# A change to a kernel

A Trainium2 kernel in raw Bass. Each change is traced through the code before it is run; then its result is given, and at the end why.

## The inputs

From the reference program:

~~~python
D_MODEL = 1024
BATCH = 1
SEQ = 1024
DEPTH = 1
CHUNK = 64
Q_BLOCK = 128
MEM_LEN = 256
NORM_EPS = 1e-6
MIX_WIDTH = D_MODEL
MLA_WIDTH = MIX_WIDTH // 2
RWKV_WIDTH = MIX_WIDTH - MLA_WIDTH
MLA_HEADS = 8
MLA_V_DIM = MLA_WIDTH // MLA_HEADS
MLA_NOPE_DIM = MLA_V_DIM
MLA_ROPE_DIM = MLA_NOPE_DIM // 2
MLA_Q_RANK = 3 * D_MODEL // 16
MLA_KV_RANK = D_MODEL // 8
ROPE_THETA = 10000.0
RWKV_HEAD = 64
RWKV_HEADS = RWKV_WIDTH // RWKV_HEAD
DECAY_RANK = 32
ICL_RANK = 32
GATE_RANK = 96
VRES_RANK = 32
GN_EPS = 64e-5
CA_HEADS = 4
CA_HEAD_DIM = D_MODEL // CA_HEADS
D_FF = 4 * D_MODEL
MLA_COLS = MLA_Q_RANK + MLA_KV_RANK + MLA_ROPE_DIM
RWKV_COLS0 = 3 * RWKV_WIDTH + DECAY_RANK + ICL_RANK + GATE_RANK
RWKV_COLS = RWKV_COLS0 + VRES_RANK
IN_COLS0 = MLA_COLS + RWKV_COLS0
IN_COLS = MLA_COLS + RWKV_COLS
kernel_name = "hybrid_mla_rwkv7_stream_encoder"
~~~

The reference program's inputs, by name, type and shape:

~~~text
x: float32 [1, 1024, 1024]
mem: float32 [1, 256, 1024]
positions: int32 [1, 1024]
mix_norm: float32 [1, 1024]
w_in_first: float32 [1024, 2048]
w_in_rest: float32 [0, 1024, 2080]
shift_mu_first: float32 [1696]
shift_mu_rest: float32 [0, 1728]
mla_q_norm: float32 [1, 192]
mla_w_uq: float32 [1, 192, 768]
mla_kv_norm: float32 [1, 128]
mla_w_ukv: float32 [1, 128, 1024]
mla_out_norm: float32 [1, 512]
rwkv_w0: float32 [1, 512]
rwkv_w2: float32 [1, 32, 512]
rwkv_a0: float32 [1, 512]
rwkv_a2: float32 [1, 32, 512]
rwkv_g2: float32 [1, 96, 512]
rwkv_v0: float32 [0, 512]
rwkv_v2: float32 [0, 32, 512]
rwkv_k_k: float32 [1, 512]
rwkv_k_a: float32 [1, 512]
rwkv_r_k: float32 [1, 8, 64]
rwkv_ln_w: float32 [1, 512]
rwkv_ln_b: float32 [1, 512]
w_out: float32 [1, 1024, 1024]
ca_norm: float32 [1, 1024]
mem_norm: float32 [1024]
ca_wq: float32 [1, 1024, 1024]
ca_wkv: float32 [1, 1024, 2048]
ca_wo: float32 [1, 1024, 1024]
mlp_norm: float32 [1, 1024]
mlp_w_up: float32 [1, 1024, 4096]
mlp_w_down: float32 [1, 4096, 1024]
final_norm: float32 [1024]
~~~

## The kernel

This version passes the check below. Parts that the changes do not touch are left out, as marked.

~~~python
from contextlib import ExitStack
import math
import numpy as np
import concourse.bass as bass
from concourse import mybir
F32 = mybir.dt.float32
F32R = mybir.dt.float32r
I32 = mybir.dt.int32
ACT = mybir.ActivationFunctionType
ALU = mybir.AluOpType
AX_X = mybir.AxisListType.X
P = 128
D = 1024
S = 1024
KT = D // P
NW = S // P
HALF = 512
MEM = 256
# ... lines 19 to 21 left out
BLK = 16
# ... lines 23 to 25 left out
MLA_HEADS = 8
PAIRS = 4
CA_HEADS = 4
QR, KVR, ROPE = 192, 128, 32
# ... lines 30 to 36 left out
V_MIX, V_CA, V_MLP, V_FIN, V_MEM, V_MU = 0, 8, 16, 24, 32, 40
# ... lines 38 to 42 left out
C_HO, C_ONE, C_INV, C_SGN, C_NH, C_PI2, C_EM, C_EP = 1920, 1922, 1923, 1924, 1925, 1941, 1942, 1943
# ... lines 44 to 50 stand in the diff
    part, free = i[:, None], i[None, :]
# ... lines 52 to 63 left out
    half = ROPE // 2
# ... lines 65 to 84 left out
        self.sem, self.names, self.n = semaphore, names, len(names)
# ... lines 86 to 88 left out
    def at(self, name, turn=0):
        return (turn + 1) * self.n + self.pos[name]
# ... lines 91 to 94 left out
def build(nc, x_t, mem_t, pos, wall, vecs, con_d, headw, wv_d, lora_d, out_t):
# ... lines 96 to 117 stand in the diff
        vech = sb("vech", [P, 12])
# ... lines 119 to 124 stand in the diff
        def two(b):
            return PS[:, b:b + 2, :].rearrange("p a n -> p (a n)")
# ... lines 127 to 132 stand in the diff
        mK = hs_[:, 2048:3072]
# ... lines 134 to 179 left out
        rST = tmp[:, :, :].rearrange("p a (c h n) -> p (a c) h n", h=2, n=HD)
# ... lines 181 to 202 stand in the diff
        a_stored, a_blocks_loaded, x_blocks_stored = sem("a_stored"), sem("a_blocks_loaded"), sem("x_blocks_stored")
        xx_loaded = [sem(f"xx_loaded{g}") for g in range(NW // 2)]
# ... lines 205 to 213 stand in the diff
        sq_ready = sem("sq_ready")
# ... lines 215 to 230 stand in the diff
                                            "var1", "var", "rstd", "one", "csc", "css", "kr1", "kr2", "kr",
# ... lines 232 to 234 left out
        M_PE = Steps(sem("mla_pe"), ["q", "k", "s0", "s1", "t0"]
# ... lines 236 to 244 left out
        MO_DVE = Steps(sem("mla_out_dve"), ["var", "rstd", "norm", "out"])
# ... lines 246 to 292 left out
        dve_names += ["yc0", "yc1", "var", "yn0", "yn1", "yl", "yb", "out0", "out"]
# ... lines 294 to 300 stand in the diff
                                             ([f"s{g + 1}"] if g < 7 else []) + [f"t{g}"]
                                             + ([f"o{g // 2 - 1}"] if g in (2, 4, 6) else [])] + ["o3"])
        C_ACT = Steps(sem("ca_act"), [x for g in range(8) for x in
# ... lines 304 to 333 stand in the diff
            for k in (1, 2):
                sp.dma_start(matrices[k], zeros).then_inc(zeros_stored, 16)
            with sp.Fori(0, PAIRS) as p:
                sp.wait_ge(R_PE.sem, R_PE.at("lg1", p - 1))
                sp.dma_start(lora, lora_d[bass.ds(p, 1)].rearrange("a p n -> (a p) n")).then_inc(lora_loaded, 16)
                sp.wait_ge(M_PE.sem, M_PE.at("k", 2 * p - 1))
                sp.dma_start(headw_sb, headw[bass.ds(p, 1)].rearrange("a p n -> (a p) n")).then_inc(headw_loaded, 16)
# ... lines 341 to 348 left out
                sp.wait_ge(M_PE.sem, M_PE.at("o7", 2 * p))
                nc.sync.sem_inc(sp_turn, 1)
                sp.wait_ge(x_blocks_stored, 32 * (p + 1))
                for w in range(NW):
                    for k in range(2):
                        sp.dma_start(rXX[w][:, k], window_in_dram(1 + k, w)).then_inc(xx_loaded[w // 2], 16)
            sp.wait_ge(R_DVE.sem, R_DVE.at("out", PAIRS - 1))
# ... lines 356 to 388 stand in the diff
# ... lines 389 to 398 left out
                pool.wait_ge(R_DVE.sem, R_DVE.at("kt", p))
# ... lines 400 to 413 left out
# ... lines 414 to 425 stand in the diff
                        pool.wait_ge(acc_free, U_O + 2)
                    pool.wait_ge(C_PE.sem, C_PE.at(f"o{2 * a + 1}", i - 1))
                    nc.gpsimd.sem_inc(pool_turn, 1)
                    for k in range(2):
                        nc.gpsimd.tensor_copy(cQh[a][:, k, :], cQ[:, bass.ds(4 * i + (2 * a + k), 1), :].rearrange(
                            "p a t -> p (a t)")).then_inc(ca_stage, 1)
# ... lines 432 to 459 stand in the diff
                    last = nc.tensor.matmul(PS[:, 4, w:w + 1], ssum[:, win(w)], con[:, C_ONE:C_ONE + 1],
# ... lines 461 to 463 left out
                for w in range(NW):
                    last = nc.tensor.matmul(PS[:, 5 + w // 4, P * (w % 4):P * (w % 4) + P],
# ... lines 466 to 476 stand in the diff
                nc.tensor.matmul(PS[:, half, :], con[96:P, C_E1:C_E1 + P], proj[96:P, T_GK, hs], start=True, stop=True)
                last = nc.tensor.matmul(PS[:, 2 + half, :], con[96:P, C_E2:C_E2 + P], proj[96:P, T_GK, hs],
# ... lines 479 to 507 left out
            with pe.Fori(0, PAIRS) as p:
                def halves(k):
                    return slice(HALF * k, HALF * k + HALF)
                def head(hd, between):
# ... lines 512 to 542 left out
                    def turn(q):
# ... lines 544 to 801 left out
                last.then_inc(MO_PE.sem, MO_PE.one("turn"))
            pe.wait_ge(mm_dve, 8)
# ... lines 804 to 806 left out
            pe.wait_ge(mm_dve, 10)
            for w in range(2):
# ... lines 809 to 843 stand in the diff
# ... lines 844 to 846 left out
                    if g >= 2:
                        pe.wait_ge(C_ACT.sem, C_ACT.at(f"e{g - 2}", i))
                    else:
                        pe.wait_ge(C_ACT.sem, C_ACT.at(f"e{g + 6}", i - 1))
# ... lines 851 to 857 left out
                def cturn(g):
                    pe.wait_ge(C_DVE.sem, C_DVE.at(f"p{g}", i))
                    if g >= 2:
                        pe.wait_ge(C_DVE.sem, C_DVE.at(f"c{g - 2}", i))
                    else:
                        pe.wait_ge(C_DVE.sem, C_DVE.at(f"c{g + 6}", i - 1))
                    for k in range(2):
                        for w in range(2):
                            last = nc.tensor.transpose(PS[:, 6 + g % 2, win(2 * k + w)], cP[g % 2][:, w, win(k)], ident)
                    last.then_inc(C_PE.sem, C_PE.one(f"t{g}"))
# ... lines 868 to 876 stand in the diff
                                                    cPT[o % 2][:, k, :], start=(k == 0), stop=(k == 1))
                    last.then_inc(C_PE.sem, C_PE.one(f"o{o}"))
                cscores(0)
                for g in range(8):
# ... lines 881 to 883 left out
                    if g in (2, 4, 6):
# ... lines 885 to 900 stand in the diff
        def _(act):
            for st in (M_ACT, MO_ACT, R_ACT, C_ACT):
                nc.scalar.sem_inc(st.sem, st.n)
            def square(i, src):
                nc.scalar.activation(tmp[:, i % 2, :], src, ACT.Square).then_inc(sq_ready, 1)
# ... lines 906 to 924 stand in the diff
# ... lines 925 to 927 left out
            nc.scalar.activation(mCos, mT[1], ACT.Sin, bias=con[:, C_PI2:C_PI2 + 1], scale=-1.0).then_inc(
# ... lines 929 to 937 left out
            with act.Fori(0, PAIRS) as p:
# ... lines 939 to 970 left out
                def during_first(q):
                    if q == "qk":
                        for k in range(2):
                            act.wait_ge(R_PE.sem, R_PE.at(f"lw{k}", p))
                            nc.scalar.sem_inc(act_turn, 1)
                            nc.scalar.activation(rT1[:, halves(k)], PS[:, 7, :], ACT.Tanh, bias=par(0),
                                                 scale=0.5).then_inc(R_ACT.sem, R_ACT.one(f"tw{k}"))
                    if q == 0:
                        for k in range(2):
                            act.wait_ge(R_PE.sem, R_PE.at(f"la{k}", p))
                            nc.scalar.sem_inc(act_turn, 1)
                            nc.scalar.activation(rK[:, halves(k)], PS[:, 7, :], ACT.Tanh, bias=par(4),
                                                 scale=0.5).then_inc(R_ACT.sem, R_ACT.one(f"ta{k}"))
# ... lines 984 to 1041 left out
                        nc.scalar.activation(rT1, rY, ACT.Square).then_inc(R_ACT.sem, R_ACT.one("ysq"))
# ... lines 1043 to 1103 stand in the diff
                    if g >= 2:
# ... lines 1105 to 1107 left out
                    for w in range(2):
                        c = 2 * g + w
                        e = nc.scalar.activation(cP[g % 2][:, w, :], PS[:, 4 + g % 2, MEM * w:MEM * w + MEM], ACT.Exp,
                                                 bias=cBias[:, c:c + 1], scale=CA_SCALE, accum_out=cSum[:, c:c + 1])
                    e.then_inc(C_ACT.sem, C_ACT.one(f"e{g}"))
# ... lines 1113 to 1134 stand in the diff
            nc.vector.sem_inc(acc_free, 2)
            nc.vector.sem_inc(hid_ready, 2)
            for st in (M_DVE, MO_DVE, R_DVE, C_DVE):
                nc.vector.sem_inc(st.sem, st.n)
            def norm(n):
                dve.wait_ge(nsum_ready, n + 1)
                nc.vector.tensor_scalar(small[:, 0:8], PS[:, 4, 0:NW], 1.0 / D, EPS, ALU.mult, ALU.add).then_inc(
# ... lines 1142 to 1162 stand in the diff
                    nc.vector.tensor_copy(ssum[:, :], tmp[:, 0, :]).then_inc(sq_added, 1)
                else:
                    dve.wait_ge(sq_added, kt)
                    nc.vector.tensor_tensor(ssum[:, :], ssum[:, :], tmp[:, kt % 2, :], ALU.add).then_inc(sq_added, 1)
            dve.wait_ge(vec_loaded, 16)
            nc.vector.tensor_scalar(omu[:, :], vec[:, V_MU:V_MU + 16], -1.0, 1.0, ALU.mult, ALU.add).then_inc(vec_made, 1)
# ... lines 1169 to 1182 stand in the diff
                                                   ALU.mult, ALU.add).then_inc(acc_free, 1)
# ... lines 1184 to 1238 left out
            with dve.Fori(0, PAIRS) as p:
# ... lines 1240 to 1345 left out
                        r(nc.vector.tensor_tensor(rK, rT1, rWi, ALU.mult), "kt")
# ... lines 1347 to 1360 left out
                def substitute(columns):
                    for j in columns:
                        shape = [P, BLK - 1 - j, j + 1]
# ... lines 1364 to 1447 left out
                def mo(ins, name):
                    ins.then_inc(MO_DVE.sem, MO_DVE.one(name))
                    dve.wait_ge(MO_DVE.sem, MO_DVE.at(name, p))
# ... lines 1451 to 1455 left out
                mo(nc.vector.tensor_tensor(o_all, o_all, mSt.rearrange("p (a n) -> p a n", n=1).broadcast_to(
# ... lines 1457 to 1481 stand in the diff
            dve.wait_ge(mm_pe, 1)
            nc.vector.tensor_scalar(small[:, 32:34], PS[:, 4, 0:2], 1.0 / D, EPS, ALU.mult, ALU.add).then_inc(mm_dve, 1)
            dve.wait_ge(mm_act, 2)
# ... lines 1485 to 1515 stand in the diff
                def own(name):
                    dve.wait_ge(C_DVE.sem, C_DVE.at(name, i))
# ... lines 1518 to 1524 left out
                def normalise(g):
                    cols = slice(2 * g, 2 * g + 2)
                    dve.wait_ge(C_ACT.sem, C_ACT.at(f"e{g}", i))
# ... lines 1528 to 1531 left out
                def copy_cpt(g):
                    dve.wait_ge(C_PE.sem, C_PE.at(f"t{g}", i))
# ... lines 1534 to 1545 stand in the diff
                    if g < 7:
# ... lines 1547 to 1584 stand in the diff
                nc.vector.scalar_tensor_tensor(proj[:, kt, :], H[:, kt, :], vec[:, V_FIN + kt:V_FIN + kt + 1], two(5),
# ... lines 1586 to 1600 left out
    at = mla + 3 * rw
# ... lines 1602 to 1641 left out
def kernel(**inputs):
# ... lines 1643 to 1646 left out
    for name, a in layout(**inputs).items():
        a = np.ascontiguousarray(a)
        arrays[f"in_{name}_dram"] = a
        args.append(nc.dram_tensor(f"in_{name}_dram", a.shape, mybir.dt.from_np(a.dtype), kind="ExternalInput").ap())
    args.append(nc.dram_tensor("out_0_dram", (KT, P, S), F32, kind="ExternalOutput").ap())
# ... lines 1652 to 1654 left out
~~~

## The check

Each version is built for the chip and then run in the instruction-level simulator with its race detector on. The run must end, and the outputs must be finite and agree with the reference within bounds. A version can fail by a data race, a semaphore race, a deadlock, NaN or inf, wrong values, a read of memory that it has not written, or a refusal by the build. The simulator fills memory that was never written with NaN and refuses most reads of bytes that still belong to an earlier tile.

## Change 1, to the kernel above

~~~diff
--- before.py
+++ after.py
@@ -44,7 +44,7 @@
 NCON = 1944
 U_IN, U_OUT, U_MK, U_MV, U_Q, U_O, U_MLP = 0, 16, 24, 32, 40, 48, 56
 UNITS = U_MLP + 64
-MEM_UNITS = U_Q - U_MK
+RING = 4
 def constants():
     c = np.zeros((P, NCON), np.float32)
     i = np.arange(P)
@@ -96,22 +96,13 @@
     with ExitStack() as ctx:
         def sb(name, shape, dt=F32):
             return ctx.enter_context(nc.sbuf_tensor(name, shape, dt))
-        def overlay(*specs):
-            made, size = [], 0
-            for name, shape, dt in specs:
-                with nc.sbuf_tensor(name, shape, dt) as t:
-                    made.append(t)
-                size = max(size, int(np.prod(shape[1:])))
-            sb(specs[0][0] + "_place", [P, size])
-            return made
         def sem(name):
             return ctx.enter_context(nc.semaphore(name))
-        xn, sa = overlay(("xn", [P, KT, 2, S], F32R), ("sa", [P, 16384], F32))
-        proj, hid, sbx, memr = overlay(("proj", [P, 16, S], F32), ("hid", [P, KT, 2, S], F32R),
-                                       ("sbx", [P, 16384], F32), ("memr", [P, 16384], F32R))
+        sa = sb("sa", [P, 16384])
+        proj = sb("proj", [P, 16, S])
         H = sb("H", [P, KT, S])
-        wraw, sc_w = overlay(("wraw", [P, 2, KT * P], F32), ("sc_w", [P, 2048], F32))
-        wsp, sc_s = overlay(("wsp", [P, 2, KT, 2, P], F32R), ("sc_s", [P, 4096], F32))
+        sc_w = sb("sc_w", [P, 2048])
+        sc_s = sb("sc_s", [P, 4096])
         con = sb("con", [P, NCON])
         vec = sb("vec", [P, NV])
         omu = sb("omu", [P, 16])
@@ -119,6 +110,7 @@
         small = sb("small", [P, 128])
         tmp = sb("tmp", [P, 2, S])
         ssum = sb("ssum", [P, S])
+        small_mem = sb("mem_sum", [P, MEM])[:, :]
         mOsq = sb("o_squares", [P, HD])[:, :]
         ident = con[:, C_ID:C_ID + P]
         PS = ctx.enter_context(nc.psum_tensor("PS", [P, 8, HALF], F32))
@@ -127,6 +119,10 @@
         def win(w):
             return slice(P * w, P * w + P)
         hs_ = H[:, :, :].rearrange("p k t -> p (k t)")
+        sbx = proj[:, :, :].rearrange("p k t -> p (k t)")
+        xn = sa[:, 0:8192].rearrange("p (k t) -> p k t", k=KT)
+        hid = proj[:, 0:KT, :]
+        ring = sc_s[:, :].rearrange("p (b k n) -> p b k n", b=RING, k=KT)
         mV = sa[:, 12288:16384].rearrange("p (w n) -> p w n", w=NW)
         mO = hs_[:, 0:1024].rearrange("p (w n) -> p w n", w=NW)
         mQ = hs_[:, 1024:2048]
@@ -181,22 +177,21 @@
         rWT = small[0:HD, 32:64].rearrange("p (c h) -> p c h", h=2)
         def mixed(t):
             return proj[:, T_K + t if t < 4 else T_R + t - 4, :]
-        cQ = sbx[:, 0:8192].rearrange("p (k t) -> p k t", k=KT)
         cMem = sbx[:, 0:2048].rearrange("p (k t) -> p k t", k=KT)
         cMt = sbx[:, 2048:4096].rearrange("p (k t) -> p k t", k=KT)
-        cMs = sbx[:, 16128:16384]
-        cK = sbx[:, 8192:10240].rearrange("p (k t) -> p k t", k=KT)
-        cV = sbx[:, 10240:12288].rearrange("p (k t) -> p k t", k=2)
-        memn = memr[:, 12288:16384].rearrange("p (k a t) -> p k a t", k=KT, a=2)
-        cVT = [sbx[:, 4096 + MEM * n:4096 + MEM * n + MEM] for n in range(2)]
-        cVh = [sbx[:, 12288 + 512 * n:12800 + 512 * n].rearrange("p (k n) -> p k n", k=2) for n in range(2)]
-        cP = [sbx[:, 13312 + 512 * n:13824 + 512 * n].rearrange("p (w n) -> p w n", w=2) for n in range(2)]
-        cPT = [sbx[:, 14336 + 1024 * n:15360 + 1024 * n].rearrange("p (k q) -> p k q", k=2) for n in range(2)]
-        cQh = [tmp[:, :, :], sa[:, 14336:16384].rearrange("p (k t) -> p k t", k=2)]
+        cV = sbx[:, 2048:4096].rearrange("p (k t) -> p k t", k=2)
+        memn = sbx[:, 12288:14336].rearrange("p (k t) -> p k t", k=KT)
+        cK = sbx[:, 14336:16384].rearrange("p (k t) -> p k t", k=KT)
+        cQ = sa[:, 8192:16384].rearrange("p (k t) -> p k t", k=KT)
+        cMs = small_mem
+        cVh = [sbx[:, 4096 + 512 * n:4608 + 512 * n].rearrange("p (k n) -> p k n", k=2) for n in range(2)]
+        cP = [sbx[:, 5120 + 512 * n:5632 + 512 * n].rearrange("p (w n) -> p w n", w=2) for n in range(2)]
+        cPT = [sbx[:, 6144 + 1024 * n:7168 + 1024 * n].rearrange("p (k q) -> p k q", k=2) for n in range(2)]
+        cQh = [sbx[:, 8192 + 2048 * n:10240 + 2048 * n].rearrange("p (k t) -> p k t", k=2) for n in range(2)]
         cMax, cBias, cSum, cInv = (small[:, 16 * n:16 * n + 16] for n in range(4))
         con_loaded, vec_loaded = sem("con_loaded"), sem("vec_loaded")
         x_loaded = [sem(f"x_loaded{k}") for k in range(KT)]
-        raw_loaded = [sem("raw_loaded0"), sem("raw_loaded1")]
+        w_loaded = [sem(f"w_loaded{b}") for b in range(RING)]
         pos_loaded, wv_loaded, headw_loaded = sem("pos_loaded"), sem("wv_loaded"), sem("headw_loaded")
         lora_loaded, mem_loaded = sem("lora_loaded"), sem("mem_loaded")
         zeros_made, zeros_stored = sem("zeros_made"), sem("zeros_stored")
@@ -205,9 +200,6 @@
         sp_turn = sem("sp_turn")
         stored = sem("stored")
         vec_made = sem("vec_made")
-        w_split = sem("w_split")
-        w_head = sem("w_head")
-        mem_head, mem_split = sem("mem_head"), sem("mem_split")
         acc_ready = sem("acc_ready")
         acc_free = sem("acc_free")
         proj_part = sem("proj_part")
@@ -215,16 +207,11 @@
         sq_added = sem("sq_added")
         nsum_ready, var_ready, std_ready, rstd_ready, nb_ready = (
             sem("nsum_ready"), sem("var_ready"), sem("std_ready"), sem("rstd_ready"), sem("nb_ready"))
-        scaled = sem("scaled")
-        head_ready = sem("head_ready")
         xn_ready = sem("xn_ready")
-        h_added = sem("h_added")
         ssum_zero = sem("ssum_zero")
         pool_turn = sem("pool_turn")
         act_turn = sem("act_turn")
-        relu_ready, hsq_ready, hhead_ready, hid_ready = (
-            sem("relu_ready"), sem("hsq_ready"), sem("hhead_ready"), sem("hid_ready"))
-        ca_hi, ca_lo = sem("ca_hi"), sem("ca_lo")
+        hid_ready = sem("hid_ready")
         out_scaled = sem("out_scaled")
         MP_ACT = Steps(sem("mla_pre_act"), ["sq1", "sq2", "sq3", "sin", "cos", "std"] + [f"v{w}" for w in range(NW)])
         MP_DVE = Steps(sem("mla_pre_dve"), ["posf", "ang", "turns", "m1", "r1", "m2", "r2", "clamp", "abs",
@@ -294,7 +281,6 @@
         pool_names += ["gpow"]
         R_PE, R_ACT, R_DVE, R_POOL = (Steps(sem("rwkv_pe"), pe_names), Steps(sem("rwkv_act"), act_names),
                                       Steps(sem("rwkv_dve"), dve_names), Steps(sem("rwkv_pool"), pool_names))
-        vt_copied, vt_turned = sem("vt_copied"), sem("vt_turned")
         mm_act, mm_dve, mm_pe = sem("mem_act"), sem("mem_dve"), sem("mem_pe")
         ca_stage = sem("ca_stage")
         C_PE = Steps(sem("ca_pe"), ["s0"] + [x for g in range(8) for x in
@@ -304,30 +290,28 @@
                                       [f"e{g}"] + ([f"h{g // 2 - 1}"] if g in (3, 5, 7) else [])] + ["h3"])
         C_DVE = Steps(sem("ca_dve"), ["m0", "b0"] + [x for g in range(8) for x in
                                                      [f"r{g}", f"p{g}"] + ([f"m{g + 1}", f"b{g + 1}"] if g < 7 else [])
-                                                     + ([f"c{g - 1}"] if g else [])
-                                                     + ([f"l{g // 2 - 2}"] if g in (4, 6) else [])]
-                      + ["c7", "l2", "l3"])
+                                                     + ([f"c{g - 1}"] if g else [])]
+                      + ["c7"])
         STEPS = (MP_ACT, MP_DVE, MP_PE, MO_PE, MO_ACT, MO_DVE, M_PE, M_ACT, M_DVE, R_PE, R_ACT, R_DVE, R_POOL, C_PE, C_ACT, C_DVE)
-        def by_pool(u):
-            return u - MEM_UNITS if u >= U_Q else u
+        def done(u):
+            return u + RING + 1
+        def freed(u):
+            return u + 3
         block = ctx.enter_context(nc.Block())
         @block.sync
         def _(sp):
             def weights(u0, n):
-                with sp.Fori(0, n // 2) as i:
-                    for k in range(2):
-                        if U_MK + 2 <= u0 <= U_Q + 1:
-                            sp.wait_ge(mem_split, 2 * i + (u0 - U_MK - 1 + k))
-                        else:
-                            sp.wait_ge(w_split, 2 * i + (by_pool(u0) + k + 1))
-                        sp.dma_start(wraw[:, k, :], wall[bass.ds(2 * i + (u0 + k), 1)].rearrange(
-                            "a p n -> (a p) n")).then_inc(raw_loaded[k], 16)
+                with sp.Fori(0, n // RING) as i:
+                    for b in range(RING):
+                        sp.wait_ge(acc_ready, RING * i + done(u0 + b - RING))
+                        sp.dma_start(ring[:, b], wall[bass.ds(RING * i + (u0 + b), 1)].rearrange(
+                            "a p (k n) -> (a p) k n", k=KT)).then_inc(w_loaded[b], 16)
             for kt in range(KT):
                 sp.dma_start(H[:, kt, :], x_t[kt]).then_inc(x_loaded[kt], 16)
             sp.dma_start(vec[:, :], vecs).then_inc(vec_loaded, 16)
             sp.dma_start(con[:, :], con_d).then_inc(con_loaded, 16)
             weights(U_IN, 16)
-            sp.wait_ge(acc_ready, U_OUT + 2)
+            sp.wait_ge(acc_ready, done(U_OUT - 1))
             sp.dma_start(posi, pos.broadcast_to([P, S])).then_inc(pos_loaded, 16)
             sp.dma_start(wv_sb, wv_d).then_inc(wv_loaded, 16)
             sp.wait_ge(zeros_made, 1)
@@ -356,33 +340,17 @@
             sp.wait_ge(MO_DVE.sem, MO_DVE.at("out", PAIRS - 1))
             sp.wait_ge(M_PE.sem, M_PE.at("o7", MLA_HEADS - 1))
             sp.dma_start(cMem, mem_t.rearrange("k p t -> p k t")).then_inc(mem_loaded, 16)
-            weights(U_OUT, 2)
+            weights(U_OUT, RING)
             for kt in range(KT):
-                sp.wait_ge(xn_ready, KT + kt + 1)
                 sp.dma_start(H[:, kt, :], x_t[kt]).then_inc(x_loaded[kt], 16)
-            weights(U_OUT + 2, U_MK - U_OUT)
-            weights(U_MK + 2, MEM_UNITS)
-            weights(U_Q + 2, UNITS - U_Q - 2)
+            weights(U_OUT + RING, UNITS - U_OUT - RING)
             for kt in range(KT):
                 sp.wait_ge(out_scaled, kt + 1)
                 sp.dma_start(out_t[kt], proj[:, kt, :]).then_inc(stored, 16)
             sp.wait_ge(stored, 16 * KT)
         @block.gpsimd
         def _(pool):
-            def split_weights(u0, n):
-                with pool.Fori(0, n // 2) as i:
-                    for k in range(2):
-                        raw = wraw[:, k, :].rearrange("p (k n) -> p k n", k=KT)
-                        pool.wait_ge(raw_loaded[k], 16 * (i + (u0 // 2 + 1)))
-                        pool.wait_ge(acc_ready, 2 * i + (u0 + k + 1))
-                        nc.gpsimd.sem_inc(pool_turn, 1)
-                        nc.gpsimd.tensor_copy(wsp[:, k, :, 0, :], raw).then_inc(w_head, 1)
-                        pool.wait_ge(w_head, 2 * i + (by_pool(u0) + k + 1))
-                        nc.gpsimd.tensor_tensor(wsp[:, k, :, 1, :], raw, wsp[:, k, :, 0, :].bitcast(F32),
-                                                ALU.subtract).then_inc(w_split, 1)
-            nc.gpsimd.sem_inc(w_split, 2)
             nc.gpsimd.sem_inc(R_POOL.sem, R_POOL.n)
-            split_weights(U_IN, 16)
             with pool.Fori(0, PAIRS) as p:
                 pool.wait_ge(R_DVE.sem, R_DVE.at("kkm", p))
                 nc.gpsimd.tensor_tensor(rSt[:, 16:32], rSt[:, 0:16], con[:, C_NH:C_NH + 16],
@@ -414,12 +382,7 @@
                 pool.wait_ge(R_DVE.sem, R_DVE.at("var", p))
                 nc.gpsimd.tensor_tensor(rSt[:, 16:32], rSt[:, 0:16], con[:, C_NH:C_NH + 16],
                                         ALU.pow).then_inc(R_POOL.sem, R_POOL.one("gpow"))
-            pool.wait_ge(R_PE.sem, R_PE.at("lg1", PAIRS - 1))
-            pool.wait_ge(M_PE.sem, M_PE.at("k", MLA_HEADS - 1))
-            split_weights(U_OUT, U_MK - U_OUT)
-            split_weights(U_Q, U_O - U_Q)
             pool.wait_ge(acc_free, U_Q + 4)
-            pool.wait_ge(xn_ready, 3 * KT)
             with pool.Fori(0, CA_HEADS // 2) as i:
                 for a in range(2):
                     if a == 1:
@@ -432,28 +395,30 @@
                     for k in range(2):
                         nc.gpsimd.tensor_copy(cVh[a][:, k, :], cV[:, k, bass.ds(512 * i + 256 * a, 256)]).then_inc(
                             ca_stage, 1)
-            split_weights(U_O, UNITS - U_O)
         @block.tensor
         def _(pe):
-            nc.tensor.sem_inc(acc_ready, 2)
+            nc.tensor.sem_inc(acc_ready, RING)
             for st in (M_PE, MO_PE, R_PE, C_PE):
                 nc.tensor.sem_inc(st.sem, st.n)
             def gemm(u0, n, src, ready):
-                with pe.Fori(0, n // 2) as i:
-                    for k in range(2):
-                        unit(2 * i + (u0 + k), k, src, ready, u0 >= U_Q)
-            def unit(u, k, src, ready, after_memory=True):
-                pe.wait_ge(w_split, u + (3 - MEM_UNITS if after_memory else 3))
+                with pe.Fori(0, n // RING) as i:
+                    for b in range(RING):
+                        unit(RING * i + (u0 + b), i + u0 // RING, b, src, ready)
+            def unit(u, turn, b, src, ready):
+                k = b % 2
+                pe.wait_ge(w_loaded[b], 16 * (turn + 1))
                 pe.wait_ge(acc_free, u + 1)
                 for kt in range(KT):
                     ready(kt)
-                    for a, b in ((0, 0), (0, 1), (1, 0)):
-                        for half in range(2):
-                            last = nc.tensor.matmul(
-                                PS[:, 2 * k + half, :], wsp[:, k, kt, a, :],
-                                src[:, kt, b, HALF * half:HALF * half + HALF],
-                                start=(kt == 0 and (a, b) == (0, 0)), stop=(kt == KT - 1 and a == 1))
+                    for half in range(2):
+                        last = nc.tensor.matmul(PS[:, 2 * k + half, :], ring[:, b, kt, :],
+                                                src(kt)[:, HALF * half:HALF * half + HALF],
+                                                start=(kt == 0), stop=(kt == KT - 1))
                 last.then_inc(acc_ready, 1)
+            def of_xn(kt):
+                return xn[:, kt, :]
+            def of_hid(kt):
+                return hid[:, kt, :]
             def norm(n):
                 pe.wait_ge(sq_added, KT * (n + 1))
                 for w in range(NW):
@@ -466,11 +431,11 @@
                                             small[:, 16 + w:17 + w].broadcast_to([P, P]), ident,
                                             start=True, stop=True)
                 last.then_inc(nb_ready, 1)
-            def split_ready(n):
+            def xn_at(n):
                 return lambda kt: pe.wait_ge(xn_ready, KT * n + kt + 1)
             pe.wait_ge(con_loaded, 16)
             norm(0)
-            gemm(U_IN, 16, xn, split_ready(0))
+            gemm(U_IN, 16, of_xn, xn_at(0))
             pe.wait_ge(acc_free, U_OUT + 2)
             for half in range(2):
                 hs = slice(HALF * half, HALF * half + HALF)
@@ -809,35 +774,31 @@
                 last = nc.tensor.matmul(PS[:, 7, P * w + 64:P * w + 64 + P], small[:, 36 + w:37 + w].broadcast_to([P, P]),
                                         ident, start=True, stop=True)
             last.then_inc(mm_pe, 1)
-            gemm(U_OUT, 8, xn, split_ready(1))
-            with pe.Fori(0, 4) as i:
-                for k in range(2):
-                    pe.wait_ge(mem_split, 2 * i + (k + 1))
-                    pe.wait_ge(acc_free, 2 * i + (U_MK + k + 1))
-                    pe.wait_ge(mm_dve, 10 + 2 * KT)
+            def mixed_ready(kt):
+                if kt == 0:
+                    pe.wait_ge(R_DVE.sem, R_DVE.at("out", PAIRS - 1))
+                    pe.wait_ge(MO_DVE.sem, MO_DVE.at("out", PAIRS - 1))
+            gemm(U_OUT, 8, mixed, mixed_ready)
+            pe.wait_ge(mm_dve, 10 + KT)
+            with pe.Fori(0, 2) as i:
+                for b in range(RING):
+                    pe.wait_ge(w_loaded[b], 16 * (i + (U_MK // RING + 1)))
+                    pe.wait_ge(acc_free, RING * i + (U_MK + b + 1))
                     for kt in range(KT):
-                        for a, b in ((0, 0), (0, 1), (1, 0)):
-                            last = nc.tensor.matmul(PS[:, 2 * k, 0:MEM], wsp[:, k, kt, a, :], memn[:, kt, b, :],
-                                                    start=(kt == 0 and (a, b) == (0, 0)), stop=(kt == KT - 1 and a == 1))
+                        last = nc.tensor.matmul(PS[:, 2 * (b % 2), 0:MEM], ring[:, b, kt, :], memn[:, kt, :],
+                                                start=(kt == 0), stop=(kt == KT - 1))
                     last.then_inc(acc_ready, 1)
             norm(1)
-            def turn_values(u):
-                pe.wait_ge(vt_copied, u + 1)
-                for t in range(2):
-                    last = nc.tensor.transpose(PS[:, 2 * (u % 2) + 1, win(t)], cVT[u % 2][:, win(t)], ident)
-                last.then_inc(vt_turned, 1)
-            for u in range(8):
-                pe.wait_ge(mem_split, 8 + u + 1)
-                pe.wait_ge(acc_free, U_MV + u + 1)
-                for kt in range(KT):
-                    for a, b in ((0, 0), (0, 1), (1, 0)):
-                        last = nc.tensor.matmul(PS[:, 2 * (u % 2), 0:MEM], wsp[:, u % 2, kt, a, :], memn[:, kt, b, :],
-                                                start=(kt == 0 and (a, b) == (0, 0)), stop=(kt == KT - 1 and a == 1))
-                last.then_inc(acc_ready, 1)
-                if u >= 1:
-                    turn_values(u - 1)
-            turn_values(7)
-            gemm(U_Q, 8, xn, split_ready(2))
+            with pe.Fori(0, 2) as i:
+                for b in range(RING):
+                    pe.wait_ge(w_loaded[b], 16 * (i + (U_MV // RING + 1)))
+                    pe.wait_ge(acc_free, RING * i + (U_MV + b + 1))
+                    for t in range(2):
+                        for kt in range(KT):
+                            last = nc.tensor.matmul(PS[:, 2 * (b % 2), win(t)], memn[:, kt, win(t)], ring[:, b, kt, :],
+                                                    start=(kt == 0), stop=(kt == KT - 1))
+                    last.then_inc(acc_ready, 1)
+            gemm(U_Q, 8, of_xn, xn_at(1))
             pe.wait_ge(acc_free, U_O + 2)
             with pe.Fori(0, CA_HEADS // 2) as i:
                 def cscores(g):
@@ -868,9 +829,9 @@
                 def cvalues(o):
                     pe.wait_ge(C_DVE.sem, C_DVE.at(f"c{2 * o + 1}", i))
                     if o >= 2:
-                        pe.wait_ge(C_DVE.sem, C_DVE.at(f"l{o - 2}", i))
+                        pe.wait_ge(C_ACT.sem, C_ACT.at(f"h{o - 2}", i))
                     else:
-                        pe.wait_ge(C_DVE.sem, C_DVE.at(f"l{o + 2}", i - 1))
+                        pe.wait_ge(C_ACT.sem, C_ACT.at(f"h{o + 2}", i - 1))
                     for m in range(2):
                         for k in range(2):
                             last = nc.tensor.matmul(PS[:, 2 * (o % 2) + m, :], cVh[o // 2][:, k, win(m)],
@@ -885,16 +846,16 @@
                         cvalues(g // 2 - 1)
                 cvalues(3)
             def ca_ready(kt):
-                pe.wait_ge(C_DVE.sem, C_DVE.at("l3", 1))
-            gemm(U_O, 8, xn, ca_ready)
+                pe.wait_ge(C_ACT.sem, C_ACT.at("h3", 1))
+            gemm(U_O, 8, of_xn, ca_ready)
             norm(2)
             with pe.Fori(0, 4) as c:
-                with pe.Fori(0, 4) as i:
-                    for k in range(2):
-                        unit(16 * c + 2 * i + (U_MLP + k), k, xn, split_ready(3))
-                with pe.Fori(0, 4) as i:
-                    for k in range(2):
-                        unit(16 * c + 2 * i + (U_MLP + 8 + k), k, hid,
+                with pe.Fori(0, 2) as i:
+                    for b in range(RING):
+                        unit(16 * c + RING * i + (U_MLP + b), 4 * c + i + U_MLP // RING, b, of_xn, xn_at(2))
+                with pe.Fori(0, 2) as i:
+                    for b in range(RING):
+                        unit(16 * c + RING * i + (U_MLP + 8 + b), 4 * c + i + (U_MLP + 8) // RING, b, of_hid,
                              lambda kt: pe.wait_ge(hid_ready, 8 * c + kt + 3))
             norm(3)
         @block.scalar
@@ -906,19 +867,14 @@
             def norm(n):
                 act.wait_ge(var_ready, n + 1)
                 nc.scalar.activation(small[:, 8:16], small[:, 0:8], ACT.Sqrt).then_inc(std_ready, 1)
-            def heads(n):
-                for kt in range(KT):
-                    act.wait_ge(scaled, KT * n + kt + 1)
-                    nc.scalar.copy(xn[:, kt, 0, :], tmp[:, kt % 2, :]).then_inc(head_ready, 1)
             for kt in range(KT):
                 act.wait_ge(x_loaded[kt], 16)
                 if kt >= 2:
                     act.wait_ge(sq_added, kt - 1)
                 square(kt, H[:, kt, :])
             norm(0)
-            heads(0)
             act.wait_ge(acc_free, U_OUT + 2)
-            act.wait_ge(acc_ready, U_OUT + 2)
+            act.wait_ge(acc_ready, done(U_OUT - 1))
             nc.scalar.activation(mQ, proj[:, T_CQ, :], ACT.Square).then_inc(MP_ACT.sem, MP_ACT.one("sq1"))
             nc.scalar.activation(mK[0:HD], proj[0:HD, T_CQWA, :], ACT.Square).then_inc(MP_ACT.sem, MP_ACT.one("sq2"))
             nc.scalar.activation(mP[0], proj[:, T_CKV, :], ACT.Square).then_inc(MP_ACT.sem, MP_ACT.one("sq3"))
@@ -1043,61 +999,37 @@
                 head(1, during_second)
                 act.wait_ge(MO_DVE.sem, MO_DVE.at("var", p))
                 nc.scalar.activation(mSt, mSt, ACT.Sqrt).then_inc(MO_ACT.sem, MO_ACT.one("std"))
-            for kt in range(KT):
-                act.wait_ge(R_DVE.sem, R_DVE.at("out", PAIRS - 1))
-                act.wait_ge(MO_DVE.sem, MO_DVE.at("out", PAIRS - 1))
-                nc.scalar.copy(xn[:, kt, 0, :], mixed(kt)).then_inc(head_ready, 1)
             act.wait_ge(mem_loaded, 16)
             nc.scalar.activation(cMt, cMem, ACT.Square).then_inc(mm_act, 1)
             def residual_squares(u0, n):
                 with act.Fori(0, 4) as i:
                     for k in range(2):
-                        act.wait_ge(h_added, 2 * i + (u0 + k + 1))
+                        act.wait_ge(acc_free, 2 * i + freed(u0 + k))
                         act.wait_ge(sq_added, 2 * i + (KT * n + k - 1))
                         square(k, H[:, bass.ds(2 * i + k, 1), :].rearrange("p a t -> p (a t)"))
             act.wait_ge(mm_dve, 9)
             nc.scalar.activation(small[:, 34:36], small[:, 32:34], ACT.Sqrt).then_inc(mm_act, 1)
-            for kt in range(KT):
-                act.wait_ge(mm_dve, 10 + kt + 1)
-                nc.scalar.copy(memn[:, kt, 0, :], cMt[:, kt, :]).then_inc(mm_act, 1)
-            def value_columns(u):
-                act.wait_ge(acc_ready, U_MV + u + 3)
-                nc.scalar.copy(cVT[u % 2], PS[:, 2 * (u % 2), 0:MEM]).then_inc(vt_copied, 1)
-            def value_rows(u):
-                act.wait_ge(vt_turned, u + 1)
-                nc.scalar.copy(cV[:, :, win(u)], PS[:, 2 * (u % 2) + 1, 0:MEM].rearrange(
-                    "p (t n) -> p t n", t=2)).then_inc(acc_free, 1)
-            residual_squares(0, 1)
+            residual_squares(U_OUT, 1)
             with act.Fori(0, 4) as i:
                 for k in range(2):
-                    act.wait_ge(acc_ready, 2 * i + (U_MK + k + 3))
+                    act.wait_ge(acc_ready, 2 * i + done(U_MK + k))
                     nc.scalar.copy(cK[:, bass.ds(2 * i + k, 1), :].rearrange("p a t -> p (a t)"),
                                    PS[:, 2 * k, 0:MEM]).then_inc(acc_free, 1)
             norm(1)
-            for kt in range(KT):
-                act.wait_ge(scaled, KT + kt + 1)
-                nc.scalar.copy(xn[:, kt, 0, :], tmp[:, kt % 2, :]).then_inc(head_ready, 1)
-                act.wait_ge(raw_loaded[kt % 2], 16 * ((U_MV + kt) // 2 + 1))
-                act.wait_ge(acc_ready, U_MV + kt + 1)
-                nc.scalar.copy(wsp[:, kt % 2, :, 0, :], wraw[:, kt % 2, :].rearrange(
-                    "p (k n) -> p k n", k=KT)).then_inc(mem_head, 1)
-                if kt >= 1:
-                    value_columns(kt - 1)
-                if kt >= 2:
-                    value_rows(kt - 2)
-            value_columns(7)
-            value_rows(6)
-            value_rows(7)
+            for u in range(8):
+                act.wait_ge(acc_ready, done(U_MV + u))
+                nc.scalar.copy(cV[:, :, win(u)], PS[:, 2 * (u % 2), 0:MEM].rearrange(
+                    "p (t n) -> p t n", t=2)).then_inc(acc_free, 1)
             with act.Fori(0, 4) as i:
                 for k in range(2):
-                    act.wait_ge(acc_ready, 2 * i + (U_Q + k + 3))
+                    act.wait_ge(acc_ready, 2 * i + done(U_Q + k))
                     nc.scalar.copy(cQ[:, bass.ds(2 * i + k, 1), :].rearrange("p a t -> p (a t)"),
                                    two(2 * k)).then_inc(acc_free, 1)
             with act.Fori(0, CA_HEADS // 2) as i:
                 def cheads(o):
                     act.wait_ge(C_PE.sem, C_PE.at(f"o{o}", i))
                     half = HALF * (o % 2)
-                    nc.scalar.copy(xn[:, bass.ds(4 * i + 2 * (o // 2), 2), 0, half:half + HALF],
+                    nc.scalar.copy(xn[:, bass.ds(4 * i + 2 * (o // 2), 2), half:half + HALF],
                                    PS[:, 2 * (o % 2):2 * (o % 2) + 2, :]).then_inc(C_ACT.sem, C_ACT.one(f"h{o}"))
                 for g in range(8):
                     act.wait_ge(C_DVE.sem, C_DVE.at(f"b{g}", i))
@@ -1113,22 +1045,16 @@
                     if g in (3, 5, 7):
                         cheads(g // 2 - 1)
                 cheads(3)
-            residual_squares(8, 2)
+            residual_squares(U_O, 2)
             norm(2)
-            heads(2)
-            def hidden(c):
+            with act.Fori(0, 4) as c:
                 with act.Fori(0, 4) as i:
                     for k in range(2):
-                        n = 8 * c + 2 * i
-                        act.wait_ge(acc_ready, 16 * c + 2 * i + (U_MLP + k + 3))
-                        act.wait_ge(hid_ready, n + (k + 1))
-                        nc.scalar.activation(tmp[:, k, :], two(2 * k), ACT.Relu).then_inc(relu_ready, 1)
-                        act.wait_ge(hsq_ready, n + (k + 1))
-                        nc.scalar.copy(hid[:, bass.ds(2 * i + k, 1), 0, :].rearrange("p a t -> p (a t)"),
-                                       tmp[:, k, :]).then_inc(hhead_ready, 1)
-            with act.Fori(0, 4) as c:
-                hidden(c)
-            residual_squares(40, 3)
+                        act.wait_ge(acc_ready, 16 * c + 2 * i + done(U_MLP + k))
+                        act.wait_ge(hid_ready, 8 * c + 2 * i + (k + 1))
+                        act.wait_ge(acc_free, 16 * c + 2 * i + freed(U_MLP + k - 1))
+                        nc.scalar.activation(tmp[:, k, :], two(2 * k), ACT.Relu).then_inc(acc_free, 1)
+            residual_squares(UNITS - 8, 3)
             norm(3)
         @block.vector
         def _(dve):
@@ -1142,21 +1068,11 @@
                     var_ready, 1)
                 dve.wait_ge(std_ready, n + 1)
                 nc.vector.reciprocal(small[:, 16:24], small[:, 8:16]).then_inc(rstd_ready, 1)
-            def scale_and_split(n, pas, gain, between=lambda kt: None):
-                def rest(kt):
-                    dve.wait_ge(head_ready, KT * pas + kt + 1)
-                    nc.vector.tensor_tensor(xn[:, kt, 1, :], tmp[:, kt % 2, :], xn[:, kt, 0, :].bitcast(F32),
-                                            ALU.subtract).then_inc(xn_ready, 1)
+            def scale(n, gain):
                 dve.wait_ge(nb_ready, n + 1)
                 for kt in range(KT):
-                    if kt >= 2:
-                        dve.wait_ge(xn_ready, KT * pas + kt - 1)
-                    nc.vector.scalar_tensor_tensor(tmp[:, kt % 2, :], H[:, kt, :], vec[:, gain + kt:gain + kt + 1],
-                                                   two(5), ALU.mult, ALU.mult).then_inc(scaled, 1)
-                    if kt >= 1:
-                        rest(kt - 1)
-                    between(kt)
-                rest(KT - 1)
+                    nc.vector.scalar_tensor_tensor(xn[:, kt, :], H[:, kt, :], vec[:, gain + kt:gain + kt + 1],
+                                                   two(5), ALU.mult, ALU.mult).then_inc(xn_ready, 1)
             for kt in range(KT):
                 dve.wait_ge(sq_ready, kt + 1)
                 if kt == 0:
@@ -1169,14 +1085,14 @@
             nc.vector.tensor_scalar(vech[:, 0:8], vec[:, V_W0:V_W0 + 8], 0.5, None, ALU.mult).then_inc(vec_made, 1)
             nc.vector.tensor_scalar(vech[:, 8:12], vec[:, V_KA:V_KA + 4], 0.5, None, ALU.mult).then_inc(vec_made, 1)
             norm(0)
-            scale_and_split(0, 0, V_MIX)
+            scale(0, V_MIX)
             dve.wait_ge(vec_made, 3)
             with dve.Fori(0, 8) as i:
                 for k in range(2):
                     u = 2 * i + k
                     cur = proj[:, bass.ds(u, 1), :].rearrange("p a t -> p (a t)")
                     rest = proj[:, bass.ds(u, 1), 1:S].rearrange("p a t -> p (a t)")
-                    dve.wait_ge(acc_ready, u + 3)
+                    dve.wait_ge(acc_ready, u + done(0))
                     nc.vector.tensor_scalar(cur, two(2 * k), omu[:, bass.ds(u, 1)], None, ALU.mult).then_inc(proj_part, 1)
                     dve.wait_ge(proj_part, u + 1)
                     nc.vector.scalar_tensor_tensor(rest, two(2 * k)[:, 0:S - 1], vec[:, bass.ds(u + V_MU, 1)], rest,
@@ -1457,25 +1373,19 @@
                     [P, 16, HD]), ALU.mult), "norm")
                 dve.wait_ge(MO_PE.sem, MO_PE.at("turn", p))
                 mo(nc.vector.tensor_scalar(tile(T_K), two(4), par(V_ON), None, ALU.mult), "out")
-            for kt in range(KT):
-                dve.wait_ge(head_ready, KT + kt + 1)
-                nc.vector.tensor_tensor(xn[:, kt, 1, :], mixed(kt), xn[:, kt, 0, :].bitcast(F32),
-                                        ALU.subtract).then_inc(xn_ready, 1)
             dve.wait_ge(mm_act, 1)
             nc.vector.tensor_copy(cMs, cMt[:, 0, :]).then_inc(mm_dve, 1)
             for kt in range(1, KT):
                 dve.wait_ge(mm_dve, kt)
                 nc.vector.tensor_tensor(cMs, cMs, cMt[:, kt, :], ALU.add).then_inc(mm_dve, 1)
-            def residual(u0, j0, n):
+            def residual(u0, n):
                 nc.vector.memset(ssum[:, :], 0.0).then_inc(ssum_zero, 1)
                 dve.wait_ge(ssum_zero, n)
                 with dve.Fori(0, 4) as i:
                     for k in range(2):
                         tile = H[:, bass.ds(2 * i + k, 1), :].rearrange("p a t -> p (a t)")
-                        dve.wait_ge(acc_ready, 2 * i + (u0 + k + 3))
-                        nc.vector.tensor_tensor(tile, two(2 * k), tile, ALU.add).then_inc(h_added, 1)
-                        dve.wait_ge(h_added, 2 * i + (j0 + k + 1))
-                        nc.vector.sem_inc(acc_free, 1)
+                        dve.wait_ge(acc_ready, 2 * i + done(u0 + k))
+                        nc.vector.tensor_tensor(tile, two(2 * k), tile, ALU.add).then_inc(acc_free, 1)
                         dve.wait_ge(sq_ready, 2 * i + (KT * n + k + 1))
                         dve.wait_ge(sq_added, 2 * i + (KT * n + k))
                         nc.vector.tensor_tensor(ssum[:, :], ssum[:, :], tmp[:, k, :], ALU.add).then_inc(sq_added, 1)
@@ -1485,31 +1395,13 @@
             nc.vector.reciprocal(small[:, 36:38], small[:, 34:36]).then_inc(mm_dve, 1)
             dve.wait_ge(mm_pe, 2)
             for kt in range(KT):
-                nc.vector.scalar_tensor_tensor(cMt[:, kt, :], cMem[:, kt, :], vec[:, V_MEM + kt:V_MEM + kt + 1],
+                nc.vector.scalar_tensor_tensor(memn[:, kt, :], cMem[:, kt, :], vec[:, V_MEM + kt:V_MEM + kt + 1],
                                                PS[:, 7, 64:64 + MEM], ALU.mult, ALU.mult).then_inc(mm_dve, 1)
             for kt in range(KT):
-                dve.wait_ge(mm_act, 2 + kt + 1)
-                nc.vector.tensor_tensor(memn[:, kt, 1, :], cMt[:, kt, :], memn[:, kt, 0, :].bitcast(F32),
-                                        ALU.subtract).then_inc(mm_dve, 1)
-            for kt in range(KT):
                 dve.wait_ge(x_loaded[kt], 32)
-            residual(U_OUT, 0, 1)
-            with dve.Fori(0, 4) as i:
-                for k in range(2):
-                    raw = wraw[:, k, :].rearrange("p (k n) -> p k n", k=KT)
-                    dve.wait_ge(raw_loaded[k], 16 * (i + (U_MK // 2 + 1)))
-                    dve.wait_ge(acc_ready, 2 * i + (U_MK + k + 1))
-                    nc.vector.tensor_copy(wsp[:, k, :, 0, :], raw).then_inc(mem_head, 1)
-                    dve.wait_ge(mem_head, 2 * i + (k + 1))
-                    nc.vector.tensor_tensor(wsp[:, k, :, 1, :], raw, wsp[:, k, :, 0, :].bitcast(F32),
-                                            ALU.subtract).then_inc(mem_split, 1)
-            def value_weights(kt):
-                raw = wraw[:, kt % 2, :].rearrange("p (k n) -> p k n", k=KT)
-                dve.wait_ge(mem_head, 8 + kt + 1)
-                nc.vector.tensor_tensor(wsp[:, kt % 2, :, 1, :], raw, wsp[:, kt % 2, :, 0, :].bitcast(F32),
-                                        ALU.subtract).then_inc(mem_split, 1)
+            residual(U_OUT, 1)
             norm(1)
-            scale_and_split(1, 2, V_CA, value_weights)
+            scale(1, V_CA)
             with dve.Fori(0, CA_HEADS // 2) as i:
                 def c(ins, name):
                     ins.then_inc(C_DVE.sem, C_DVE.one(name))
@@ -1534,12 +1426,6 @@
                     j = g % 4
                     c(nc.vector.tensor_copy(cPT[j // 2][:, :, 256 * (j % 2):256 * (j % 2) + 256],
                                             PS[:, 6 + g % 2, :].rearrange("p (k n) -> p k n", k=2)), f"c{g}")
-                def crest(o):
-                    dve.wait_ge(C_ACT.sem, C_ACT.at(f"h{o}", i))
-                    half = HALF * (o % 2)
-                    dst = xn[:, bass.ds(4 * i + 2 * (o // 2), 2), :, half:half + HALF]
-                    c(nc.vector.tensor_tensor(dst[:, :, 1, :], PS[:, 2 * (o % 2):2 * (o % 2) + 2, :],
-                                              dst[:, :, 0, :].bitcast(F32), ALU.subtract), f"l{o}")
                 crow_max(0)
                 for g in range(8):
                     normalise(g)
@@ -1547,38 +1433,25 @@
                         crow_max(g + 1)
                     if g:
                         copy_cpt(g - 1)
-                    if g in (4, 6):
-                        crest(g // 2 - 2)
                 copy_cpt(7)
-                crest(2)
-                crest(3)
-            residual(U_O, 8, 2)
+            residual(U_O, 2)
             norm(2)
-            scale_and_split(2, 3, V_MLP)
+            scale(2, V_MLP)
             def hidden(c):
                 with dve.Fori(0, 4) as i:
                     for k in range(2):
-                        n = 8 * c + 2 * i
-                        dve.wait_ge(relu_ready, n + (k + 1))
-                        nc.vector.tensor_tensor(tmp[:, k, :], tmp[:, k, :], tmp[:, k, :], ALU.mult).then_inc(
-                            hsq_ready, 1)
-                        nc.vector.sem_inc(acc_free, 1)
-                        dve.wait_ge(hhead_ready, n + (k + 1))
-                        dve.wait_ge(hsq_ready, n + (k + 1))
-                        dst = hid[:, bass.ds(2 * i + k, 1), :, :].rearrange("p a b t -> p (a b) t")
-                        nc.vector.tensor_tensor(dst[:, 1, :], tmp[:, k, :], dst[:, 0, :].bitcast(F32),
-                                                ALU.subtract).then_inc(hid_ready, 1)
+                        dve.wait_ge(acc_free, 16 * c + 2 * i + freed(U_MLP + k))
+                        nc.vector.tensor_tensor(hid[:, bass.ds(2 * i + k, 1), :].rearrange("p a t -> p (a t)"),
+                                                tmp[:, k, :], tmp[:, k, :], ALU.mult).then_inc(hid_ready, 1)
             with dve.Fori(0, 3) as c:
                 hidden(c)
                 with dve.Fori(0, 4) as i:
                     for k in range(2):
                         tile = H[:, bass.ds(2 * i + k, 1), :].rearrange("p a t -> p (a t)")
-                        dve.wait_ge(acc_ready, 16 * c + 2 * i + (U_MLP + 8 + k + 3))
-                        nc.vector.tensor_tensor(tile, two(2 * k), tile, ALU.add).then_inc(h_added, 1)
-                        dve.wait_ge(h_added, 8 * c + 2 * i + (16 + k + 1))
-                        nc.vector.sem_inc(acc_free, 1)
+                        dve.wait_ge(acc_ready, 16 * c + 2 * i + done(U_MLP + 8 + k))
+                        nc.vector.tensor_tensor(tile, two(2 * k), tile, ALU.add).then_inc(acc_free, 1)
             hidden(3)
-            residual(UNITS - 8, 40, 3)
+            residual(UNITS - 8, 3)
             norm(3)
             dve.wait_ge(nb_ready, 4)
             for kt in range(KT):
~~~

### Trace

1. The hunks in order.
- Constants: `RING = 4` replaces `MEM_UNITS`.
- Allocation: overlays go. `sa`, `proj`, `sc_w` and `sc_s` become plain fp32 tensors and `mem_sum` is new.
- Views: `xn` = sa 0:8192, `hid` = proj tiles 0-7, `ring` = four 1024-column slots of `sc_s`. `cQ`, `cK`, `cV`, `memn`, `cVh`, `cP`, `cPT` and `cQh` move.
- Semaphores: `w_loaded[0..3]` is added, split/head semaphores go, and `C_DVE` loses its `l` steps.
- SP: `weights` feeds the ring directly. The `xn_ready` wait before the H reload goes.
- Pool: weight splitting and its waits go.
- PE: one fp32 product replaces three split products. U_OUT reads `mixed`, MV swaps operands, and `cvalues` waits on `h`.
- ACT and DVE: head/rest splits go. `acc_free` is incremented by the residual add and by Relu.

2. Space. Large tensors: 65536+65536+32768+8192+16384 = 188416 bytes. Then con 7776, omu 64, vech 48, small 512, tmp 8192, ssum 4096, o_squares 256, mem_sum 1024, giving 210384 plus 4·NV. The Trainium skill puts usable SBUF at about 208 KiB, leaving about 2,400 bytes, so NV may reach about 600. NV is left out, but the vector offsets shown (V_MU = 40 with 16 columns) are far smaller. This fits.

3. Ring counts. PE starts `acc_ready` at 4, so unit u finishes at u+5 = `done(u)`. SP loads unit u after `done(u-4)` = u+1: unit 0 needs 1 (held), unit 4 needs 5 (unit 0 finished), unit 119 needs 120 (unit 115 finished). All bases 0, 16, 24, 32, 40, 48, 56 and 64 divide by 4, so slot b is u mod 4. The turn is u//4: unit 16 waits 16·5, unit 56 waits 16·15, unit 119 waits 16·30. Loads number 4+1+25 = 30 per slot. Each load follows the consumer of the previous load in that slot, so two DMAs never share a semaphore in flight. The source view `(a p) k n` is [128,8,128], matching `ring[:, b]`.

4. Is `sc_s` still in use when U_OUT weights land? SP waits for `R_DVE "out"`, `MO_DVE "out"` and `M_PE "o7"`, last turns, before `weights(U_OUT, RING)`. PE "k" precedes "o7" in PE order. The gate product "lg1" must precede the RWKV output it scales; the exact consumer is left out. The old Pool's explicit wait is gone, but PE's "turn" is the last PE step of the pair loop, and DVE waits for it before "out". The Trainium skill states that MATMULs complete in program order, so lg1 is covered through "turn" regardless of consumer.

5. Does the H reload lose an order with its `xn_ready` wait? ACT's last loop instruction is `"std"`, which feeds DVE "norm", PE "turn" and "out". ACT is strict FIFO. SP has waited for both "out" steps, so the scratch in H is finished with. DVE reads it back after `x_loaded[kt]` reaches 32.

6. `mixed` is now read by PE throughout U_OUT. Does anything overwrite it meanwhile? DMA and Square write tiles 0-3; DVE writes `memn` in tiles 12-13. Tile constants T_K and T_R are left out. The first four tiles carry CQ, CQWA, CKV and GK by name, leaving twelve for R, K and V; K and R occupying 4-11 would fit all placements. `cVh`, `cP`, `cPT` and `cQh` in tiles 4-11 are written only after U_OUT. The printed lines cannot settle tiles 12-13, so this is a remaining risk.

7. Memory norm. `mm_dve` counts 8 sums, 9 variance, 10 reciprocal, 18 for eight `memn` writes. PE waits `10 + KT` = 18 before MK. `cMem` remains intact because `memn` is separate. `cV` over `cMt` is written after MV products, long after the sums that read `cMt`.

8. MV operands: `memn[:, kt, win(t)]` stationary, `ring[:, b, kt, :]` moving, output memory rows by 128 values. This is the layout that the removed transposes produced, now in PS bank 2·(b%2), columns 128t. The t=1 group's start clears the bank's bits. Is t=0 lost? The Trainium skill states only bits are cleared, not data, and t=0 is already complete. The ACT copy `"p (t n) -> p t n"` matches.

9. `acc_free`: starts at 2, unit u frees to u+3, and unit u waits u+1. Could two engines' increments mix?
- DVE frees 16-23. ACT frees 24 only after `residual_squares(U_OUT, 1)` waited up to `freed(23)` = 26.
- ACT frees 24-47. PE waits 50 before attention, then DVE frees 48-55.
- ACT Relu for unit 56 follows squares waiting on `freed(55)`. DVE frees 64 after waiting `freed(63)` in `hidden`. Relu for 72 waits `freed(71)`.
Every handover is ordered.

10. MLP buffers. Relu for hidden unit n writes `tmp[n%2]` after `hid_ready >= n+1`; with the initial 2, unit n-2 has been squared. PE reads hid tile kt after `8c + kt + 3`. The next `hidden(c+1)` follows DVE's wait for the last second-layer unit, so hid is no longer read. The H adds lost their own-engine wait, but the next chunk's `acc_ready` wait runs through PE's `acc_free` wait, which orders them. At the end of a residual, `nb_ready` returns through PE, `sq_added`, ACT and `acc_free`, so `scale` reads finished H.

11. xn. `scale` passes raise `xn_ready` to 8, 16, 24, matching `xn_at(0..2)`. Pass 1 waits `nb_ready` 2, after scratch use in `sa`; pass 2 follows all U_O units. Banks 5 and 6 are read by `scale(1)` while MV and U_Q use banks 0-3. `cscores` touches bank 5 only after U_Q consumed every xn tile.

12. Attention. `h0,h1,h2` come at g=3,5,7, `h3` last. PE's g=2 order is s3, t2, o0, so ACT's e3 is possible before h0. `cvalues(2)` at g=6 waits h0. First turn: `at(.., -1)` is within the initial increment. Pool waits 44 = `freed(41)` for Q units 0 and 1, and 50 before a=1; by 44 U_OUT and MV are finished. Its removed `xn_ready` wait guarded `tmp`, no longer used there. ACT writes `xn` heads after U_Q, and U_O waits `h3` of turn 1.

13. Legality: fp32 matmuls with N=512 write one bank, as the gate products already do. Pool touches SBUF only. Dropping the splits does not reduce precision.

14. No counted fault emerges. The riskiest new access is PE reading `mixed` while DVE fills `memn`; the wait `mixed_ready` closes the producer side, while separation from tiles 12-13 rests on unprinted tile numbers. The `acc_free` handovers to Relu are closed by `freed(U_MLP + k - 1)`. The forecast is a pass.

Verdict before the run: it passes the check (chance of passing: 82 in 100).

### Result

The version passed the check. It also gave the right result on a Trainium2 chip.

## Why change 1 passed

A near version failed with a semaphore race:

~~~text
SemaphoreRace: Activation (I-3758) increments semaphore 132:acc_free from 26 to 27 and is not ordered after PE (I-2218)'s wait for it >= 26, which can be met by DVE (I-5398) (incremented it to 26) and also by this update: on hardware the wait may pass after either.
~~~

From that version to this one (the hunks that bear on the fault; 8 others are left out):

~~~diff
--- before.py
+++ after.py
@@ -297,4 +296,6 @@
         def done(u):
             return u + RING + 1
+        def freed(u):
+            return u + 3
         block = ctx.enter_context(nc.Block())
         @block.sync
@@ -1004,10 +1005,10 @@
                 with act.Fori(0, 4) as i:
                     for k in range(2):
-                        act.wait_ge(h_added, 2 * i + (u0 + k + 1))
+                        act.wait_ge(acc_free, 2 * i + freed(u0 + k))
                         act.wait_ge(sq_added, 2 * i + (KT * n + k - 1))
                         square(k, H[:, bass.ds(2 * i + k, 1), :].rearrange("p a t -> p (a t)"))
             act.wait_ge(mm_dve, 9)
             nc.scalar.activation(small[:, 34:36], small[:, 32:34], ACT.Sqrt).then_inc(mm_act, 1)
-            residual_squares(0, 1)
+            residual_squares(U_OUT, 1)
             with act.Fori(0, 4) as i:
                 for k in range(2):
@@ -1386,7 +1386,5 @@
                         tile = H[:, bass.ds(2 * i + k, 1), :].rearrange("p a t -> p (a t)")
                         dve.wait_ge(acc_ready, 2 * i + done(u0 + k))
-                        nc.vector.tensor_tensor(tile, two(2 * k), tile, ALU.add).then_inc(h_added, 1)
-                        dve.wait_ge(h_added, 2 * i + (j0 + k + 1))
-                        nc.vector.sem_inc(acc_free, 1)
+                        nc.vector.tensor_tensor(tile, two(2 * k), tile, ALU.add).then_inc(acc_free, 1)
                         dve.wait_ge(sq_ready, 2 * i + (KT * n + k + 1))
                         dve.wait_ge(sq_added, 2 * i + (KT * n + k))
~~~

The easiest place to break is the handover of `acc_free` from DVE to ACT after U_OUT. PE's second MK unit (25) waits for `acc_free >= 26`. DVE's add for unit 23 must supply 26; ACT's first `cK` copy supplies 27.

In the near version ACT's squares waited on `h_added` in place of `acc_free`, while DVE raised `acc_free` by a separate `nc.vector.sem_inc(acc_free, 1)` after its own `h_added` wait. PE unit 24 needs only 25, so nothing put ACT's increment after DVE's last. That fits the message: Activation's 26 to 27 against PE's wait for 26, also met by DVE. The rule is the message's.

Now DVE's add itself raises `acc_free`, and `act.wait_ge(acc_free, 2 * i + freed(u0 + k))` ends at 6 + 17 + 3 = 26 before ACT copies anything.

The kernel before change 1 had the same `h_added` and `sem_inc` pair. There DVE's MK weight split followed `residual` on its queue, and PE's `mem_split` wait put unit 24, hence ACT's copy, behind the increment. Change 1 removes that split.

In the near version the bank's read had already finished through `h_added`, so a chip would likely lose no data there; not run.

The trace in hindsight. The forecast was right. Step 9 decided it: its first handover, `freed(23)` = 26, is the one that the near version's message reports, though the trace did not say that the removed `mem_split` wait used to hold it. Recounted: the space sum 210384, loads 4 + 1 + 25 = 30 per slot, `mm_dve` 18, and `freed(71)` = 74 for unit 72. Step 6 rested on the unprinted T_K and T_R; the pass settles that `mixed` and `memn` do not clash for the checker. Step 2 rested on a guess that NV is small, which the build settles. Step 13 asserted precision without a count; the check settles only that the outputs stay within its bounds.

To carry over. When a change removes a block that also ordered two engines' increments of one shared counter, check at each handover that the next engine's increment is ordered after the previous engine's last one, or after the wait that counts it; a wait on that counter's last value does this, and a neighbouring semaphore does it only if it is raised after that increment or that wait.
